# RMSNorm epsilon folded into the squared-sum pass through an extra x column, and the first shift reduction split into two halves fed by two loads

A Trainium2 kernel in raw Bass, reviewed for correctness before it was run.

## The reference

~~~python
import jax, jax.numpy as jnp
from jax import lax
import numpy as np
D_MODEL = 1024
BATCH = 1
SEQ = 512
DEPTH = 1
D_MIX = D_MODEL
D_ATTN = D_MIX // 2
D_CONV = D_MIX - D_ATTN
N_HEADS = 8
HEAD_DIM = D_ATTN // N_HEADS
CONV_WIDTH = 3
MOBA_BLOCK = 256
MOBA_TOPK = 3
Q_CHUNK = 64
ROPE_THETA = 10000.0
EPS = 1e-6
NEG = -1e30
kernel_name = "hymba_moba_shortconv_adaln_block"
def rmsnorm(x, g):
    xf = x.astype(jnp.float32)
    y = xf * lax.rsqrt(jnp.mean(xf * xf, axis=-1, keepdims=True) + EPS)
    return (y * g.astype(jnp.float32)).astype(x.dtype)
def rope(t, positions):
    half = HEAD_DIM // 2
    inv_freq = ROPE_THETA ** (-jnp.arange(half, dtype=jnp.float32) / half)
    ang = positions.astype(jnp.float32)[..., None] * inv_freq
    cos = jnp.cos(ang)[:, :, None, :]
    sin = jnp.sin(ang)[:, :, None, :]
    t1 = t[..., :half].astype(jnp.float32)
    t2 = t[..., half:].astype(jnp.float32)
    out = jnp.concatenate([t1 * cos - t2 * sin, t2 * cos + t1 * sin], axis=-1)
    return out.astype(t.dtype)
def moba_attention(q, k, v):
    B, H, S, Dh = q.shape
    nb = -(-S // MOBA_BLOCK)
    s_pad = nb * MOBA_BLOCK
    pad = [(0, 0), (0, 0), (0, s_pad - S), (0, 0)]
    q = jnp.pad(q, pad)
    k = jnp.pad(k, pad)
    v = jnp.pad(v, pad)
    kb = k.reshape(B, H, nb, MOBA_BLOCK, Dh)
    vb = v.reshape(B, H, nb, MOBA_BLOCK, Dh)
    scale = Dh ** -0.5
    n_sel = min(MOBA_TOPK, nb - 1)
    k_mean = jnp.mean(kb.astype(jnp.float32), axis=3)
    n_chunks = s_pad // Q_CHUNK
    q_chunks = q.reshape(B, H, n_chunks, Q_CHUNK, Dh).transpose(2, 0, 1, 3, 4)
    b_ix = jnp.arange(B)[:, None, None]
    h_ix = jnp.arange(H)[None, :, None]
    blk_ids = jnp.arange(nb)
    def chunk(args):
        ci, qc = args
        q_pos = ci * Q_CHUNK + jnp.arange(Q_CHUNK)
        own = (ci * Q_CHUNK) // MOBA_BLOCK
        k_own = lax.dynamic_index_in_dim(kb, own, axis=2, keepdims=False)
        v_own = lax.dynamic_index_in_dim(vb, own, axis=2, keepdims=False)
        k_pos = own * MOBA_BLOCK + jnp.arange(MOBA_BLOCK)
        logit_own = jnp.einsum('bhqd,bhld->bhql', qc, k_own,
                               preferred_element_type=jnp.float32) * scale
        logit_own = jnp.where(k_pos[None, :] <= q_pos[:, None], logit_own, NEG)
        if n_sel == 0:
            p_own = jax.nn.softmax(logit_own, axis=-1).astype(v.dtype)
            return jnp.einsum('bhql,bhld->bhqd', p_own, v_own)
        gate = jnp.einsum('bhqd,bhnd->bhqn', qc.astype(jnp.float32), k_mean)
        gate = jnp.where(blk_ids < own, gate, NEG)
        _, sel = lax.top_k(gate, n_sel)
        valid = sel < own
        sel_flat = sel.reshape(B, H, Q_CHUNK * n_sel)
        k_sel = kb[b_ix, h_ix, sel_flat].reshape(B, H, Q_CHUNK, n_sel, MOBA_BLOCK, Dh)
        v_sel = vb[b_ix, h_ix, sel_flat].reshape(B, H, Q_CHUNK, n_sel, MOBA_BLOCK, Dh)
        logit_past = jnp.einsum('bhqd,bhqnld->bhqnl', qc, k_sel,
                                preferred_element_type=jnp.float32) * scale
        logit_past = jnp.where(valid[..., None], logit_past, NEG)
        logit_past = logit_past.reshape(B, H, Q_CHUNK, n_sel * MOBA_BLOCK)
        logits = jnp.concatenate([logit_past, logit_own], axis=-1)
        p = jax.nn.softmax(logits, axis=-1).astype(v.dtype)
        p_past = p[..., :n_sel * MOBA_BLOCK].reshape(B, H, Q_CHUNK, n_sel, MOBA_BLOCK)
        p_own = p[..., n_sel * MOBA_BLOCK:]
        return (jnp.einsum('bhqnl,bhqnld->bhqd', p_past, v_sel)
                + jnp.einsum('bhql,bhld->bhqd', p_own, v_own))
    out = lax.map(chunk, (jnp.arange(n_chunks), q_chunks))
    out = out.transpose(1, 2, 0, 3, 4).reshape(B, H, s_pad, Dh)
    return out[:, :, :S]
def short_gated_conv(b_gate, c_gate, h, w_conv):
    u = c_gate * h
    y = lax.conv_general_dilated(
        u, w_conv[:, None, :], window_strides=(1,), padding=[(CONV_WIDTH - 1, 0)],
        dimension_numbers=('NWC', 'WIO', 'NWC'), feature_group_count=u.shape[-1])
    return b_gate * y
def setup_inputs(seed: int = 0) -> dict:
    key = jax.random.key(seed)
    ks = jax.random.split(key, 13)
    d_in_cols = 4 * D_ATTN + 4 * D_CONV
    x = jax.random.normal(ks[0], (BATCH, SEQ, D_MODEL), jnp.float32)
    c = jax.random.normal(ks[1], (BATCH, D_MODEL), jnp.float32)
    offsets = jax.random.randint(ks[2], (BATCH, 1), 0, 1024, dtype=jnp.int32)
    positions = jnp.arange(SEQ, dtype=jnp.int32)[None, :] + offsets
    w_ada = jax.random.normal(ks[3], (D_MODEL, 3 * D_MODEL), jnp.float32) * (0.5 * D_MODEL ** -0.5)
    b_ada = 0.01 * jax.random.normal(ks[4], (3 * D_MODEL,), jnp.float32)
    g_norm = 1.0 + 0.02 * jax.random.normal(ks[5], (D_MODEL,), jnp.float32)
    w_in = jax.random.normal(ks[6], (D_MODEL, d_in_cols), jnp.float32) * D_MODEL ** -0.5
    w_conv = jax.random.normal(ks[7], (CONV_WIDTH, D_CONV), jnp.float32) * CONV_WIDTH ** -0.5
    g_attn_out = 1.0 + 0.02 * jax.random.normal(ks[8], (D_ATTN,), jnp.float32)
    g_conv_out = 1.0 + 0.02 * jax.random.normal(ks[9], (D_CONV,), jnp.float32)
    w_out = jax.random.normal(ks[10], (D_MIX, D_MODEL), jnp.float32) * D_MIX ** -0.5
    g_final = 1.0 + 0.02 * jax.random.normal(ks[11], (D_MODEL,), jnp.float32)
    return {"x": x, "c": c, "positions": positions, "w_ada": w_ada, "b_ada": b_ada,
            "g_norm": g_norm, "w_in": w_in, "w_conv": w_conv, "g_attn_out": g_attn_out,
            "g_conv_out": g_conv_out, "w_out": w_out, "g_final": g_final}
def reference(x, c, positions, w_ada, b_ada, g_norm, w_in, w_conv, g_attn_out,
              g_conv_out, w_out, g_final):
    B, S, _ = x.shape
    splits = [D_ATTN, 2 * D_ATTN, 3 * D_ATTN, 4 * D_ATTN,
              4 * D_ATTN + D_CONV, 4 * D_ATTN + 2 * D_CONV, 4 * D_ATTN + 3 * D_CONV]
    for _ in range(DEPTH):
        mod = jax.nn.silu(c) @ w_ada + b_ada
        shift, scale, gate = jnp.split(mod, 3, axis=-1)
        h = rmsnorm(x, g_norm) * (1.0 + scale[:, None, :]) + shift[:, None, :]
        proj = h @ w_in
        q, k, v, z_attn, b_g, c_g, h_c, z_conv = jnp.split(proj, splits, axis=-1)
        q = rope(q.reshape(B, S, N_HEADS, HEAD_DIM), positions).transpose(0, 2, 1, 3)
        k = rope(k.reshape(B, S, N_HEADS, HEAD_DIM), positions).transpose(0, 2, 1, 3)
        v = v.reshape(B, S, N_HEADS, HEAD_DIM).transpose(0, 2, 1, 3)
        y_attn = moba_attention(q, k, v).transpose(0, 2, 1, 3).reshape(B, S, D_ATTN)
        y_attn = rmsnorm(y_attn, g_attn_out) * jax.nn.silu(z_attn)
        y_conv = short_gated_conv(b_g, c_g, h_c, w_conv)
        y_conv = rmsnorm(y_conv, g_conv_out) * jax.nn.silu(z_conv)
        y = jnp.concatenate([y_attn, y_conv], axis=-1) @ w_out
        x = x + gate[:, None, :] * y
    return rmsnorm(x, g_final)
_drawn_inputs = setup_inputs
def setup_inputs(seed=0):
    import zlib
    import numpy as np
    out = dict(_drawn_inputs(seed))
    spreads = {}
    factors = {'b_ada': 6.272, 'g_norm': 7.543, 'g_attn_out': 8.0, 'g_conv_out': 8.0, 'g_final': 2.824}
    for name, (base, spread) in spreads.items():
        noise = np.random.default_rng([zlib.crc32(name.encode()), seed]).standard_normal(out[name].shape)
        drawn = base * np.exp(spread * noise) if base else spread * noise
        out[name] = __import__('jax').numpy.asarray(drawn.astype(out[name].dtype))
    for name, factor in factors.items():
        out[name] = (out[name] * factor).astype(out[name].dtype)
    return out
~~~

## The kernel before

This version passed the check below.

Parts that the change does not touch are left out, as marked.

~~~python
import concourse.bass as bass
from concourse import mybir
from contextlib import ExitStack
F32 = mybir.dt.float32
F32R = mybir.dt.float32r
I32 = mybir.dt.int32
ALU = mybir.AluOpType
ACT = mybir.ActivationFunctionType
AX = mybir.AxisListType
P = 128
BANK = 512
HD = 64
TAPS = 3
EPS = 1e-6
MASKED = 1e30
PI = 3.141592653589793
TWO_PI_INV = 1.0 / (2.0 * PI)
ROUND = 1.5 * 2.0 ** 23
PI_BELOW = 3.1415925
C_B, C_GN, C_GA, C_GC, C_WC, C_SIGN, C_INVF, C_POS, N_PRM = 0, 24, 32, 36, 40, 52, 64, 96, 100
UNITS = ["H0", "B0", "Q1", "K1", "ZC0", "ZA0", "C1", "H1", "B1", "ZC1", "Q2", "K2", "ZA1",
         "C2", "H2", "B2", "Q3", "K3", "ZC2", "C3", "H3", "B3", "ZC3", "ZA2", "ZA3"]
U = {name: n for n, name in enumerate(UNITS)}
NU = len(UNITS)
W_CONV0, W_ATTN0, NSLOT = NU, NU + 4, NU + 8
HEAD_W = 896
# ... lines 27 to 35 left out
def build(nc, x, xcols_d, c, prm_d, ada0_d, ada_d, whead_d, wslots_d, gfin_d, out):
    S, D = x.shape
    KT, TT, NP = D // P, S // P, 4
    assert S == BANK and KT == 8 and TT == 4 and D == 2 * BANK
    NADA = KT + 4
    NT = 2
    XW = NT * P
    S_AT = {3: 0, 2: 512, 0: 896, 1: 1024}
    T_AT = {0: 0, 1: 512, 3: 896, 2: 1024}
    S_ORDER = [2, 0, 3, 1]
    TRI = 1280
    SB, TB = [2 * BANK, 5 * BANK], 5 * BANK
    V_BANK = [3, 4, 5, 6]
    PIECES = [(0, 0, 512, 5), (0, 512, 1024, 6), (1, 0, 512, 7), (1, 512, 1024, 4), (2, 0, 512, 1),
              (2, 512, 1024, 0), (3, 0, 512, 2), (3, 512, 768, 3), (3, 768, 1024, 5)]
    gate_d = nc.dram_tensor("gate_row", [P, KT], F32, kind="Internal").ap()
    CONV = PIECES[:7] + [(3, 512, 1024, 3)]
    NC = len(CONV)
    with ExitStack() as ctx:
        cursor = [(nc.sbuf_base + 31) // 32 * 32]
        def at(name, offset, shape, dt=F32):
            return nc.alloc_sbuf_tensor_at(name, [P, *shape], dt, offset=offset)
        def room(size):
# ... lines 59 to 66 left out
        def sem(name):
            return ctx.enter_context(nc.semaphore(name))
# ... lines 69 to 74 left out
        w_hi = [at(f"w_hi{i}", base + 8192 * i, [D], F32R) for i in range(6)]
        w_lo = [at(f"w_lo{i}", base + 8192 * i + 4096, [D], F32R) for i in range(6)]
        raw = [sb(f"raw{i}", [D]) for i in range(3)]
        base = cursor[0]
        cos_t, sin_t = sb("cos_t", [S]), sb("sin_t", [S])
        rows = at("rows", base + 6144, [S])
        m1, m2 = sb("m1", [S]), sb("m2", [S])
        rq, rk = sb("rq", [S]), sb("rk", [S])
        qd = sb("qd", [2, S], F32R)
        x2 = at("x2", base, [TT, D])
        ang, turns = at("ang", base + 4096, [TT, 32]), at("turns", base + 4096 + 512, [TT, 32])
        posf = at("posf", base + 4096 + 1024, [TT])
        sin_k, cos_k = at("sin_k", base + 8192, [TT, P]), at("cos_k", base + 10240, [TT, P])
        qt = sb("qt", [2, S], F32R)
        base = cursor[0]
        kd = sb("kd", [2, S], F32R)
        om = at("om", base, [2, BANK])
        base = cursor[0]
        kt = sb("kt", [2, S], F32R)
        h32 = at("h32", base, [2, S])
        sq_junk = at("sq_junk", base + 2048, [BANK])
        base = cursor[0]
        v2 = sb("v2", [TT, 8, P], F32R)
        xt = at("xt", base, [TT, D])
        ya_hi, ya_lo = at("ya_hi", base, [NP, S], F32R), at("ya_lo", base + 8192, [NP, S], F32R)
        probs = [sb(f"probs{h}", [TRI]) for h in range(2)]
        pt_hi, pt_lo = sb("pt_hi", [TRI], F32R), sb("pt_lo", [TRI], F32R)
        base = cursor[0]
        cz, zc, yc = sb("cz", [S]), sb("zc", [S]), sb("yc", [S])
        xc = at("xc", base, [2, S])
        u = sb("u", [S + TAPS - 1])
        base = cursor[0]
        yc_hi, yc_lo = sb("yc_hi", [NP, S], F32R), sb("yc_lo", [NP, S], F32R)
        yc_raw, ya_raw = sb("yc_raw", [NP, S]), sb("ya_raw", [NP, S])
        ada = [at(f"ada{i}", base + 8192 * i, [2, D]) for i in range(4)]
        base = cursor[0]
        ytmp, za = sb("ytmp", [S]), sb("za", [S])
        crow = at("crow", base, [D])
        sq = sb("sq", [2, S])
        base = cursor[0]
        sqsum = sb("sqsum", [2, S])
        x_junk = at("x_junk", base, [D])
        mask = sb("mask", [S])
        ident, ones = sb("ident", [P]), sb("ones", [P])
        base = cursor[0]
        gate = sb("gate", [D])
        mod_junk = at("mod_junk", base, [D])
        base = cursor[0]
        gfin = sb("gfin", [D])
        c_bc = at("c_bc", base, [D])
        prm = sb("prm", [N_PRM])
        gs, sh, b1 = sb("gs", [KT]), sb("sh", [KT]), sb("b1", [KT])
        acc = sb("acc", [KT])
        gcol = sb("gcol", [KT])
        ssx, ssx_e, rstd = sb("ssx", [TT]), sb("ssx_e", [TT]), sb("rstd", [TT])
        nhalf = sb("nhalf", [8])
        rmin, psums, prec = sb("rmin", [8]), sb("psums", [8]), sb("prec", [8])
        sqy, ssy, rsy = sb("sqy", [2, TT]), sb("ssy", [2, TT]), sb("rsy", [2, TT])
        ss2, fin_e, fin = sb("ss2", [16]), sb("fin_e", [TT]), sb("fin", [TT])
        assert cursor[0] <= nc.sbuf_usable_end, (cursor[0], nc.sbuf_usable_end)
        ps = ctx.enter_context(nc.psum_tensor("ps", [P, 8 * BANK], F32))
        def bank(b, lo=0, hi=BANK, p0=0, p1=P):
            return ps[p0:p1, b * BANK + lo:b * BANK + hi]
        c_in, prm_in, gfin_in = sem("c_in"), sem("prm_in"), sem("gfin_in")
        x_in = [sem(f"x_in{m}") for m in range(TT)]
        xc_in = [sem(f"xc_in{j}") for j in range(NT, KT)]
        hw0_in, rows_tr, rows_ok, x_col = sem("hw0_in"), sem("rows_tr"), sem("rows_ok"), sem("x_col")
        a01_in = [sem(f"a01_in{i}") for i in range(4)]
        ada_in = [sem(f"ada_in{i}") for i in range(4)]
        raw_in = [sem(f"raw_in{i}") for i in range(3)]
        x2_in, out_done = [sem(f"x2_in{m}") for m in range(TT)], sem("out_done")
        out_left = sem("out_left")
        pool_step, ident_ok, mask_ok, ones_ok, u0_ok = (sem("pool_step"), sem("ident_ok"), sem("mask_ok"),
                                                        sem("ones_ok"), sem("u0_ok"))
        c_silu, cb_out, cb_ok = sem("c_silu"), sem("cb_out"), sem("cb_ok")
        x_sq, x_rstd, x_norm, x_norm3, x_tr = sem("x_sq"), sem("x_rstd"), sem("x_norm"), sem("x_norm3"), sem("x_tr")
        angle, trig_k, trig_tr, trig_ok = sem("angle"), sem("trig_k"), sem("trig_tr"), sem("trig_ok")
        mod_step, mod_ok, b1_ok = sem("mod_step"), sem("mod_ok"), sem("b1_ok")
        h_ok, hhi_ok, hlo_ok = sem("h_ok"), sem("hhi_ok"), sem("hlo_ok")
        hhi_half = sem("hhi_half")
        hw_hi0, hw_hi, hw_lo, chunk_done, head_out = sem("hw_hi0"), sem("hw_hi"), sem("hw_lo"), sem("chunk_done"), sem("head_out")
        s_hi, s_lo, unit_out = sem("s_hi"), sem("s_lo"), sem("unit_out")
        v_hi, v_lo = sem("v_hi"), sem("v_lo")
        rope_m, rope_r, q_split, k_split, qk_lo = (sem("rope_m"), sem("rope_r"), sem("q_split"), sem("k_split"),
                                                   sem("qk_lo"))
        dup_q, dup_k = sem("dup_q"), sem("dup_k")
        scores, row_min, exps, rec_ok, p_norm = sem("scores"), sem("row_min"), sem("exps"), sem("rec_ok"), sem("p_norm")
        p_tr, p_hi, p_lo, pv_out = sem("p_tr"), sem("p_hi"), sem("p_lo"), sem("pv_out")
        y_tmp, y_attn, za_ok, ya_gated = sem("y_tmp"), sem("y_attn"), sem("za_ok"), sem("ya_gated")
        c_copy, u_ok, tap_ok, y_conv = sem("c_copy"), sem("u_ok"), sem("tap_ok"), sem("y_conv")
        zc_ok, yc_gated = sem("zc_ok"), sem("yc_gated")
        READ_BY = {"C": c_copy, "H": u_ok, "B": y_conv, "ZC": zc_ok, "ZA": za_ok}
        sq_ok = [sem("sqc_ok"), sem("sqa_ok")]
        sq_add = [sem("sqc_add"), sem("sqa_add")]
        ssq_out, ssq_read, ssq_ok, rs_ok = sem("ssq_out"), sem("ssq_read"), sem("ssq_ok"), sem("rs_ok")
        y_hi, yc_low_ok, ya_low_ok = sem("y_hi"), sem("yc_low_ok"), sem("ya_low_ok")
        gate_out, gate_in, w_gated = sem("gate_out"), sem("gate_in"), sem("w_gated")
        acc_out, om_ok, x2_ok, x2_sq, x2_g = [sem("acc_conv"), sem("acc_attn")], sem("om_ok"), sem("x2_ok"), sem("x2_sq"), sem("x2_g")
        part_ok, x2_left = sem("part_ok"), sem("x2_left")
        fin_sum, fin_rs, fin_left, fin_right = sem("fin_sum"), sem("fin_rs"), sem("fin_left"), sem("fin_right")
        def x_columns(j):
            return xc[:, j - NT] if j < 4 else xt[:, j - 4, BANK:]
        def raw_place(r):
            return raw[r % 3], raw_in[r % 3], 16 * (r // 3 + 1)
        def slot_place(n):
            if n >= W_ATTN0:
                return wa_hi[:, n - W_ATTN0, :], wa_lo[:, n - W_ATTN0, :]
            i = (n + 4) % 6
            return w_hi[i][:, :], w_lo[i][:, :]
        def emptied(n):
            kind, p = UNITS[n][:-1], int(UNITS[n][-1])
            if kind in "QK":
                return rope_m, 2 * p + (2 if kind == "K" else 1)
            return READ_BY[kind], p + 1
        def ada_place(j):
            i = j % 4 if j < KT else j % 2
            before = [jj for jj in range(2, j) if (jj % 4 if jj < KT else jj % 2) == i]
            return ada[i], ada_in[i], 16 * (len(before) + 1)
        def group(g):
            return (yc_raw, yc_hi, yc_lo) if g == 0 else (ya_raw, ya_hi, ya_lo)
        pieces = two_pi_pieces(6, 2.0 ** -40)
        angle_steps = 1 + 2 + len(pieces) + 3
        block = ctx.enter_context(nc.Block())
        @block.sync
        def _(sp):
            def load_raw(r, src, wide):
                dst, arrived, _ = raw_place(r)
                if 3 <= r < KT + 3:
                    sp.wait_ge(hw_lo, r - 2)
                elif r >= KT + 3:
                    sp.wait_ge(s_lo, r - KT - 2)
                sp.dma_start(dst[:, 0:wide], src).then_inc(arrived, 16)
            def load_ada(j):
                dst, arrived, _ = ada_place(j)
                if j >= 4:
                    sp.wait_ge(mod_step, 2 * ((j - 4 if j < 10 else j - 2) + 1))
                sp.dma_start(dst[:, :, :], ada_d[j - 1]).then_inc(arrived, 16)
            sp.dma_start(prm[:, :], prm_d).then_inc(prm_in, 16)
            for m in range(TT):
                sp.dma_start(xt[:, m, :], x[m * P:(m + 1) * P, :]).then_inc(x_in[m], 16)
            for two in range(2):
                sp.dma_start(ada[0][:, two, :], ada0_d[two]).then_inc(a01_in[two], 16)
            sp.dma_start(raw[0][:, 0:BANK], whead_d[0][:, 0:BANK]).then_inc(hw0_in, 16)
            sp.dma_start(raw[0][:, BANK:HEAD_W], whead_d[0][:, BANK:HEAD_W]).then_inc(raw_in[0], 16)
            for j in range(KT):
                if j:
                    load_raw(j, whead_d[j], HEAD_W)
                if NT <= j + 1 < KT:
                    if j + 1 == 4:
                        sp.wait_ge(x_sq, TT)
                    sp.dma_start(x_columns(j + 1), xcols_d[:, j + 1 - NT, :]).then_inc(xc_in[j + 1 - NT], 16)
                if j == 0:
                    for two in range(2):
                        sp.dma_start(ada[1][:, two, :], ada_d[0][:, two, :]).then_inc(a01_in[2 + two], 16)
                elif j + 1 < KT:
                    load_ada(j + 1)
            def heads_together(dst, src, done):
# ... lines 232 to 243 left out
            for n in range(NSLOT):
# ... lines 245 to 251 left out
                if n == 20:
                    sp.wait_ge(mod_step, 2 * NADA)
                    sp.dma_start(gate_d, gcol[:, :]).then_inc(gate_out, 16)
                if n == W_ATTN0:
# ... lines 256 to 258 left out
                if n == NU - 1:
                    sp.wait_ge(gate_out, 16)
                    sp.dma_start(gate[:, :], gate_d.rearrange("p k -> (p k)").partition_broadcast(P)).then_inc(gate_in, 16)
                    sp.wait_ge(mod_step, 2 * NADA)
                    sp.dma_start(gfin[:, :], gfin_d.partition_broadcast(P)).then_inc(gfin_in, 16)
            for m in range(TT - 1):
# ... lines 265 to 267 left out
            m = TT - 1
            for i, lo in enumerate((BANK, BANK + 2 * P)):
                sp.wait_ge(fin_right, TT + i)
                sp.dma_start(out[m * P:(m + 1) * P, lo:lo + 2 * P], x2[:, m, lo:lo + 2 * P]).then_inc(out_done, 16)
            sp.wait_ge(out_done, 16 * (TT + 1))
            sp.wait_ge(out_left, 32)
        @block.scalar
        def _(act):
            nc.scalar.dma_start(crow[0:1, :], c).then_inc(c_in, 16)
            act.wait_ge(c_in, 16)
            nc.scalar.activation(crow[0:1, :], crow[0:1, :], ACT.Silu).then_inc(c_silu, 1)
            def square_x(m):
                act.wait_ge(x_in[m], 16)
                if m:
                    act.wait_ge(x_sq, m)
                nc.scalar.activation(x_junk[:, :], xt[:, m, :], ACT.Square, scale=D ** -0.5,
                                     accum_out=ssx[:, m:m + 1]).then_inc(x_sq, 1)
            def head_w(j):
                src, arrived, count = raw_place(j)
                act.wait_ge(arrived, count)
                if j >= 4:
                    act.wait_ge(chunk_done, j - 3)
                nc.scalar.activation(w_hi[j % 4][:, 0:HEAD_W], src[:, 0:HEAD_W], ACT.Copy).then_inc(hw_hi, 1)
            def slot(n):
                src, arrived, count = raw_place(KT + n)
                act.wait_ge(arrived, count)
                if 2 <= n < 5:
                    act.wait_ge(chunk_done, n + 3)
                elif n == 5:
                    act.wait_ge(head_out, 7)
                elif n >= W_ATTN0:
                    act.wait_ge(unit_out, NU)
                    act.wait_ge(w_gated, n - W_ATTN0 + 1)
                elif n >= 6:
                    act.wait_ge(unit_out, n - 5)
                nc.scalar.activation(slot_place(n)[0], src[:, :], ACT.Copy).then_inc(s_hi, 1)
# ... lines 304 to 314 left out
            act.wait_ge(trig_tr, 1)
            nc.scalar.activation(sin_t[:, :], bank(2), ACT.Copy, scale=prm[:, C_SIGN:C_SIGN + 1]).then_inc(trig_ok, 1)
            act.wait_ge(trig_tr, 2)
            nc.scalar.activation(cos_t[:, :], bank(3), ACT.Copy).then_inc(trig_ok, 1)
            act.wait_ge(x_rstd, TT)
            scale_last_x(0, P)
            for j in range(KT):
                if j:
                    head_w(j)
                act.wait_ge(mod_step, 2 * j + 1)
                nc.scalar.activation(gs[:, j:j + 1], acc[:, j:j + 1], ACT.Identity, scale=prm[:, C_GN + j:C_GN + j + 1],
                                     bias=b1[:, j:j + 1]).then_inc(mod_ok, 1)
                act.wait_ge(mod_ok, j + 1)
                act.wait_ge(mod_step, 2 * j + 2)
                if j < NT:
                    act.wait_ge(x_tr, j + 1)
                    xs = bank(0)
                else:
                    act.wait_ge(x_col, j - NT + 1)
                    xs = x_columns(j)
                if j >= 2:
                    act.wait_ge(hlo_ok, j - 1)
                if j == 0:
                    half = S // 2
                    nc.scalar.activation(h_hi[:, j, 0:half], bank(0, 0, half), ACT.Identity, scale=gs[:, j:j + 1],
                                         bias=sh[:, j:j + 1]).then_inc(hhi_half, 1)
                    nc.scalar.activation(h_hi[:, j, half:], bank(0, half), ACT.Identity, scale=gs[:, j:j + 1],
                                         bias=sh[:, j:j + 1]).then_inc(hhi_ok, 1)
                else:
                    nc.scalar.activation(h_hi[:, j], xs, ACT.Identity, scale=gs[:, j:j + 1],
                                         bias=sh[:, j:j + 1]).then_inc(hhi_ok, 1)
                nc.scalar.activation(h32[:, j % 2], xs, ACT.Identity, scale=gs[:, j:j + 1],
                                     bias=sh[:, j:j + 1]).then_inc(h_ok, 1)
                if j == 0:
                    scale_last_x(P, XW)
                if j >= KT - 2:
                    slot(j - (KT - 2))
            def q_high(p):
                act.wait_ge(rope_r, 2 * p + 1)
                act.wait_ge(dup_q, 64 * p)
                nc.scalar.activation(qt[:, 0], rq[:, :], ACT.Copy, scale=-(HD ** -0.5)).then_inc(q_split, 1)
            def k_high(p):
                act.wait_ge(rope_r, 2 * p + 2)
# ... lines 358 to 392 left out
            def square_y(g, p):
# ... lines 394 to 399 left out
                if p >= 2:
                    act.wait_ge(sq_add[g], p - 1)
                nc.scalar.activation(sqsum[:, g] if p == 0 else sq[:, g], src, ACT.Square).then_inc(sq_ok[g], 1)
            def y_high(g, p):
                if g == 0:
                    act.wait_ge(yc_gated, p + 1)
                    act.wait_ge(mod_step, 2 * NADA)
                else:
                    act.wait_ge(ya_gated, p + 1)
# ... lines 409 to 504 left out
            def square_out(e):
                m, lo, hi, _ = PIECES[e]
                act.wait_ge(x2_ok, NC + e + 1)
                if e:
                    act.wait_ge(x2_sq, e)
                nc.scalar.activation(sq_junk[:, 0:hi - lo], x2[:, m, lo:hi], ACT.Square, scale=D ** -0.5,
                                     accum_out=ss2[:, e:e + 1]).then_inc(x2_sq, 1)
            def scale_left(m):
                act.wait_ge(fin_rs, m + 1)
                act.wait_ge(x2_g, m + 1)
                nc.scalar.activation(x2[:, m, 0:BANK], x2[:, m, 0:BANK], ACT.Copy,
                                     scale=fin[:, m:m + 1]).then_inc(fin_left, 1)
            for e in range(len(PIECES) - 1):
                square_out(e)
                if e in (3, 5, 7):
                    scale_left((e - 3) // 2)
            m = TT - 1
            act.wait_ge(fin_rs, m + 1)
            act.wait_ge(x2_left, 1)
            for lo in (0, 2 * P):
                nc.scalar.activation(x2[:, m, lo:lo + 2 * P], om[:, 0, lo:lo + 2 * P], ACT.Copy, scale=fin[:, m:m + 1]
                                     ).then_inc(fin_left, 1)
            for i, lo in enumerate((0, 2 * P)):
                act.wait_ge(fin_left, TT + i)
                nc.scalar.dma_start(out[m * P:(m + 1) * P, lo:lo + 2 * P], x2[:, m, lo:lo + 2 * P]).then_inc(out_left, 16)
        @block.gpsimd
        def _(pool):
            nc.gpsimd.memset(ident[:, :], 0.0).then_inc(pool_step, 1)
            nc.gpsimd.memset(mask[:, :], 0.0).then_inc(pool_step, 1)
            nc.gpsimd.memset(nhalf[:, :], -0.5).then_inc(pool_step, 1)
            pool.wait_ge(pool_step, 1)
            nc.gpsimd.affine_select(out=ident[:, :], in_=ident[:, :], compare_op=ALU.not_equal, fill=1.0, base=0,
                                    pattern=[[-1, P]], channel_multiplier=1).then_inc(ident_ok, 1)
            pool.wait_ge(pool_step, 3)
            nc.gpsimd.affine_select(out=mask[:, S - P:S], in_=mask[:, S - P:S], compare_op=ALU.is_ge, fill=MASKED,
                                    base=0, pattern=[[-1, P]], channel_multiplier=1).then_inc(mask_ok, 1)
            for m in range(TT):
                pool.wait_ge(x_sq, m + 1)
                nc.gpsimd.tensor_scalar(ssx_e[:, m:m + 1], ssx[:, m:m + 1], EPS, None, ALU.add).then_inc(pool_step, 1)
                pool.wait_ge(pool_step, 4 + m)
                nc.gpsimd.tensor_tensor(rstd[:, m:m + 1], ssx_e[:, m:m + 1], nhalf[:, 0:1], ALU.pow
                                        ).then_inc(x_rstd, 1)
            src, arrived, count = raw_place(0)
            for lo, hi in ((0, BANK), (BANK, HEAD_W)):
                if lo:
                    pool.wait_ge(arrived, count)
                else:
                    pool.wait_ge(hw0_in, 16)
                nc.gpsimd.tensor_copy(w_hi[0][:, lo:hi], src[:, lo:hi]).then_inc(hw_hi0, 1)
            def slot(n):
                src = raw_place(KT + n)[0]
                hi, lo = slot_place(n)
                pool.wait_ge(s_hi, n + 1)
                nc.gpsimd.tensor_tensor(lo, src[:, :], hi.bitcast(F32), ALU.subtract).then_inc(s_lo, 1)
            def add_square(g, p):
                pool.wait_ge(sq_ok[g], p + 1)
                if p >= 2:
                    pool.wait_ge(sq_add[g], p - 1)
                nc.gpsimd.tensor_tensor(sqsum[:, g], sqsum[:, g], sq[:, g], ALU.add).then_inc(sq_add[g], 1)
            def y_rstd(g):
                pool.wait_ge(ssq_ok, g + 1)
                nc.gpsimd.tensor_tensor(rsy[:, g, :], ssy[:, g, :], nhalf[:, 0:TT], ALU.pow).then_inc(rs_ok, 1)
            def y_low(p):
                pool.wait_ge(y_hi, p + 1)
                nc.gpsimd.tensor_tensor(yc_lo[:, p], yc_raw[:, p], yc_hi[:, p].bitcast(F32), ALU.subtract
                                        ).then_inc(yc_low_ok, 1)
            pool.wait_ge(hlo_ok, KT)
            for n in range(12):
                slot(n)
# ... lines 574 to 606 left out
            for m in range(TT):
                if m < TT - 1:
                    pool.wait_ge(x2_sq, 2 * m + 1)
                    if m == 0:
                        pool.wait_ge(gfin_in, 16)
                    nc.gpsimd.tensor_tensor(x2[:, m, 0:BANK], x2[:, m, 0:BANK], gfin[:, 0:BANK], ALU.mult
                                            ).then_inc(x2_g, 1)
                pool.wait_ge(fin_sum, m + 1)
                nc.gpsimd.tensor_tensor(fin[:, m:m + 1], fin_e[:, m:m + 1], nhalf[:, 0:1], ALU.pow
                                        ).then_inc(fin_rs, 1)
        @block.vector
        def _(dve):
# ... lines 619 to 626 left out
            nc.vector.scalar_tensor_tensor(out=b1[:, :], in0=prm[:, C_B + KT:C_B + 2 * KT], scalar=1.0,
                                           in1=prm[:, C_GN:C_GN + KT], op0=ALU.add, op1=ALU.mult).then_inc(b1_ok, 1)
            nc.vector.tensor_copy(posf[:, :], prm[:, C_POS:C_POS + TT].bitcast(I32)).then_inc(b1_ok, 1)
            dve.wait_ge(b1_ok, 2)
            for m in range(TT):
# ... lines 632 to 635 left out
            for piece in pieces:
                step(nc.vector.scalar_tensor_tensor(out=ang[:, :, :], in0=turns[:, :, :], scalar=-piece,
                                                    in1=ang[:, :, :], op0=ALU.mult, op1=ALU.add))
            step(nc.vector.tensor_scalar(ang[:, :, :], ang[:, :, :], PI_BELOW, -PI_BELOW, ALU.min, ALU.max))
            step(nc.vector.scalar_tensor_tensor(out=turns[:, :, :], in0=ang[:, :, :], scalar=-1.0,
                                                in1=ang[:, :, :], op0=ALU.mult, op1=ALU.min))
            nc.vector.tensor_scalar(turns[:, :, :], turns[:, :, :], PI / 2, None, ALU.add).then_inc(angle, 1)
            def mod_half(j, two):
                if j < 2:
                    src = ada[j]
                    dve.wait_ge(a01_in[2 * j + two], 16)
                    if j == 0:
                        dve.wait_ge(cb_ok, 2)
                else:
                    src, arrived, count = ada_place(j)
                    dve.wait_ge(arrived, count)
                junk = crow if j < KT and two else mod_junk
                if j >= KT:
                    dve.wait_ge(mod_step, 2 * j + two)
                elif j:
                    dve.wait_ge(mod_step, 2 * j + two - 1)
                elif two:
                    dve.wait_ge(mod_step, 1)
                if j < KT and two == 0:
                    to, first = acc[:, j:j + 1], 0.0
                elif j < KT:
                    to, first = sh[:, j:j + 1], prm[:, C_B + j:C_B + j + 1]
                else:
                    at = 2 * (j - KT) + two
                    to, first = gcol[:, at:at + 1], prm[:, C_B + 2 * KT + at:C_B + 2 * KT + at + 1]
                dve.tensor_tensor_reduce(junk[:, :], src[:, two, :], c_bc[:, :], 1.0, first, ALU.mult, ALU.add,
                                         to).then_inc(mod_step, 1)
            def scale_x(m):
                dve.wait_ge(x_rstd, m + 1)
                nc.vector.tensor_scalar(xt[:, m, 0:XW], xt[:, m, 0:XW], rstd[:, m:m + 1], None, ALU.mult).then_inc(x_norm, 1)
            def copy_c_half(i):
                dve.wait_ge(cb_out, i + 1)
                nc.vector.tensor_copy(c_bc[:, i * BANK:(i + 1) * BANK], bank(4 + i)).then_inc(cb_ok, 1)
            scale_x(0)
            copy_c_half(0)
            scale_x(1)
            copy_c_half(1)
            scale_x(2)
            mod_half(0, 0)
            mod_half(0, 1)
            dve.wait_ge(rows_tr, 1)
            nc.vector.tensor_copy(rows[:, :], bank(1)).then_inc(rows_ok, 1)
            def scale_columns(j):
                dve.wait_ge(xc_in[j - NT], 16)
                if j == NT:
                    dve.wait_ge(rows_ok, 1)
                nc.vector.tensor_tensor(x_columns(j), x_columns(j), rows[:, :], ALU.mult).then_inc(x_col, 1)
            for j in range(KT):
                if j >= 2:
                    for two in range(2):
                        mod_half(j, two)
                dve.wait_ge(hw_hi if j else hw_hi0, j if j else 2)
                nc.vector.tensor_tensor(w_lo[j % 4][:, 0:HEAD_W], raw_place(j)[0][:, 0:HEAD_W],
                                        w_hi[j % 4][:, 0:HEAD_W].bitcast(F32), ALU.subtract).then_inc(hw_lo, 1)
                if j == 0:
                    mod_half(1, 0)
                if NT <= j + 1 < KT:
                    scale_columns(j + 1)
                dve.wait_ge(hhi_ok, j + 1)
# ... lines 700 to 704 left out
            def rope(name):
# ... lines 706 to 721 left out
                nc.vector.tensor_tensor(m2[0:64, :], bank(b, p0=64, p1=128), sin_t[64:128, :], ALU.mult)
                nc.vector.tensor_tensor(m2[64:128, :], bank(b, p0=0, p1=64), sin_t[0:64, :], ALU.mult).then_inc(rope_m, 1)
                dve.wait_ge(rope_m, count + 1)
                nc.vector.tensor_tensor(to[:, :], m1[:, :], m2[:, :], ALU.add).then_inc(rope_r, 1)
            def q_low(p):
                dve.wait_ge(q_split, p + 1)
# ... lines 728 to 741 left out
            def conv_taps(p):
                dve.wait_ge(c_copy, p + 1)
                dve.wait_ge(unit_out, U[f"H{p}"] + 1)
                if p == 0:
                    dve.wait_ge(u0_ok, 1)
                nc.vector.tensor_tensor(u[:, TAPS - 1:], cz[:, :], bank(U[f"H{p}"] % 2), ALU.mult).then_inc(u_ok, 1)
                dve.wait_ge(u_ok, p + 1)
                if p:
# ... lines 750 to 759 left out
            def conv_out(p):
                dve.wait_ge(tap_ok, 3 * p + 3)
                dve.wait_ge(unit_out, U[f"B{p}"] + 1)
                nc.vector.tensor_tensor(yc[:, :], yc[:, :], bank(U[f"B{p}"] % 2), ALU.mult).then_inc(y_conv, 1)
            def conv_gated(p):
                dve.wait_ge(zc_ok, p + 1)
                dve.wait_ge(y_conv, p + 1)
                nc.vector.scalar_tensor_tensor(out=yc_raw[:, p], in0=yc[:, :], scalar=prm[:, C_GC + p:C_GC + p + 1],
                                               in1=zc[:, :], op0=ALU.mult, op1=ALU.mult).then_inc(yc_gated, 1)
            def least(p, h):
                if p == 0 and h == 0:
# ... lines 771 to 773 left out
                for n, i in enumerate(S_ORDER):
# ... lines 775 to 778 left out
                    dve.tensor_tensor_reduce(probs[h][:, a:a + w], mask[:, S - w:S], ps[:, SB[h] + a:SB[h] + a + w], 1.0,
                                             3.0e38, ALU.add, ALU.min, rmin[:, e:e + 1]).then_inc(row_min, 1)
            def normalise(p, h):
                dve.wait_ge(exps, 8 * p + 4 * h + 4)
# ... lines 783 to 794 left out
            def join_halves(p, h):
                dve.wait_ge(y_tmp, 2 * p + h + 1)
                a, b = 64 * h, 64 * h + 64
                nc.vector.tensor_tensor(ya_raw[a:b, p], ytmp[a:b, :], bank(2 + h, p0=a, p1=b), ALU.add).then_inc(y_attn, 1)
            def attn_gated(p):
                dve.wait_ge(za_ok, p + 1)
                dve.wait_ge(sq_ok[1], p + 1)
                dve.wait_ge(y_attn, 2 * p + 2)
                nc.vector.scalar_tensor_tensor(out=ya_raw[:, p], in0=ya_raw[:, p], scalar=prm[:, C_GA + p:C_GA + p + 1],
                                               in1=za[:, :], op0=ALU.mult, op1=ALU.mult).then_inc(ya_gated, 1)
            def y_sums(g):
                dve.wait_ge(ssq_out, g + 1)
# ... lines 807 to 812 left out
            def gate_rows(n):
                src, arrived, count = raw_place(KT + n)
                dve.wait_ge(arrived, count)
                if n == W_ATTN0:
                    dve.wait_ge(gate_in, 16)
                nc.vector.tensor_tensor(src[:, :], src[:, :], gate[:, :], ALU.mult).then_inc(w_gated, 1)
            rope("Q0")
            rope("K0")
# ... lines 821 to 899 left out
            def residual(g, e):
# ... lines 901 to 906 left out
                if g == 0:
# ... lines 908 to 910 left out
                    nc.vector.scalar_tensor_tensor(out=o, in0=bank(b, 0, hi - lo), scalar=rsy[:, g, m:m + 1],
                                                   in1=gate[:, lo:hi], op0=ALU.mult, op1=ALU.mult).then_inc(om_ok, 1)
                    dve.wait_ge(om_ok, e + 1)
                    nc.vector.tensor_tensor(x2[:, m, lo:hi], x2[:, m, lo:hi], o, ALU.add).then_inc(x2_ok, 1)
                else:
                    dve.wait_ge(x2_ok, NC)
                    nc.vector.scalar_tensor_tensor(out=x2[:, m, lo:hi], in0=bank(b, 0, hi - lo), scalar=rsy[:, g, m:m + 1],
                                                   in1=x2[:, m, lo:hi], op0=ALU.mult, op1=ALU.add).then_inc(x2_ok, 1)
            for p in range(3):
                y_low(p)
# ... lines 921 to 929 left out
            def sum_out(m):
                e = 2 * m
                dve.wait_ge(x2_sq, e + 2)
                nc.vector.tensor_scalar(fin_e[:, m:m + 1], ss2[:, e:e + 1], ss2[:, e + 1:e + 2], EPS,
                                        ALU.add, ALU.add).then_inc(fin_sum, 1)
            def scale_right(m):
                dve.wait_ge(fin_rs, m + 1)
                if m == 0:
                    dve.wait_ge(gfin_in, 16)
                nc.vector.scalar_tensor_tensor(out=x2[:, m, BANK:], in0=x2[:, m, BANK:], scalar=fin[:, m:m + 1],
                                               in1=gfin[:, BANK:], op0=ALU.mult, op1=ALU.mult).then_inc(fin_right, 1)
            for e in range(len(PIECES)):
                if e == 8:
                    dve.wait_ge(x2_sq, 8)
                    nc.vector.tensor_scalar(ss2[:, 12:13], ss2[:, 6:7], ss2[:, 7:8], EPS, ALU.add, ALU.add).then_inc(part_ok, 1)
                residual(1, e)
                if e in (2, 4, 6):
# ... lines 947 to 949 left out
                if e == 6:
                    dve.wait_ge(x2_ok, NC + 7)
                    nc.vector.tensor_tensor(om[:, 0, :], x2[:, 3, 0:BANK], gfin[:, 0:BANK], ALU.mult).then_inc(x2_left, 1)
            m, lo, hi, _ = PIECES[-1]
            dve.wait_ge(part_ok, 1)
            dve.wait_ge(x2_ok, NC + len(PIECES))
            dve.tensor_tensor_reduce(om[:, 1, 0:hi - lo], x2[:, m, lo:hi], x2[:, m, lo:hi], 1.0 / D, ss2[:, 12:13], ALU.mult,
                                     ALU.add, fin_e[:, m:m + 1]).then_inc(fin_sum, 1)
            dve.wait_ge(fin_rs, TT)
            for lo in (BANK, BANK + 2 * P):
                nc.vector.scalar_tensor_tensor(out=x2[:, m, lo:lo + 2 * P], in0=x2[:, m, lo:lo + 2 * P], scalar=fin[:, m:m + 1],
                                               in1=gfin[:, lo:lo + 2 * P], op0=ALU.mult, op1=ALU.mult).then_inc(fin_right, 1)
        @block.tensor
        def _(pe):
# ... lines 964 to 983 left out
            def x_tile(j):
                if j:
                    pe.wait_ge(h_ok, j)
                for m in range(TT):
                    if j == 0:
# ... lines 989 to 993 left out
                        else:
                            keep_warm(2 * P)
                            keep_warm(P)
                            pe.wait_ge(x_rstd, TT)
                            for i in range(TT):
                                ins = nc.tensor.transpose(bank(1, i * P, (i + 1) * P),
# ... lines 1000 to 1211 left out
_INS = ["x", "c", "positions", "w_ada", "b_ada", "g_norm", "w_in", "w_conv", "g_attn_out", "g_conv_out",
        "w_out", "g_final"]
def host_layout(v):
    import numpy as np
    D, A = 1024, 512
# ... lines 1217 to 1252 left out
def kernel(**inputs):
# ... lines 1254 to 1259 left out
    for name, a in given:
        a = np.ascontiguousarray(a)
        arrays[f"in_{name}"] = a
        args.append(nc.dram_tensor(f"in_{name}", a.shape, mybir.dt.from_np(a.dtype), kind="ExternalInput").ap())
    args.append(nc.dram_tensor("out_0", inputs["x"].shape[1:], F32, kind="ExternalOutput").ap())
# ... lines 1265 to 1268 left out
~~~

## The change

The change shortens the start of the kernel. An extra column of `xt` holds sqrt(EPS·D), so the ScalarE Square pass with its accumulator gives mean(x²)+EPS directly, and the GpSimd add per row tile goes away. The second half of the first adaLN weight tile is loaded as two column halves. VectorE can then start the first partial shift reduction when half the data is in and chain the second reduction from `sh_part`.

~~~diff
--- before.py
+++ after.py
@@ -94,9 +94,9 @@
         h32 = at("h32", base, [2, S])
         sq_junk = at("sq_junk", base + 2048, [BANK])
         base = cursor[0]
         v2 = sb("v2", [TT, 8, P], F32R)
-        xt = at("xt", base, [TT, D])
+        xt = at("xt", base, [TT, D + 16])
         ya_hi, ya_lo = at("ya_hi", base, [NP, S], F32R), at("ya_lo", base + 8192, [NP, S], F32R)
         probs = [sb(f"probs{h}", [TRI]) for h in range(2)]
         pt_hi, pt_lo = sb("pt_hi", [TRI], F32R), sb("pt_lo", [TRI], F32R)
         base = cursor[0]
@@ -112,9 +112,9 @@
         crow = at("crow", base, [D])
         sq = sb("sq", [2, S])
         base = cursor[0]
         sqsum = sb("sqsum", [2, S])
-        x_junk = at("x_junk", base, [D])
+        x_junk = at("x_junk", base - 32, [D + 1])
         mask = sb("mask", [S])
         ident, ones = sb("ident", [P]), sb("ones", [P])
         base = cursor[0]
         gate = sb("gate", [D])
@@ -125,9 +125,10 @@
         prm = sb("prm", [N_PRM])
         gs, sh, b1 = sb("gs", [KT]), sb("sh", [KT]), sb("b1", [KT])
         acc = sb("acc", [KT])
         gcol = sb("gcol", [KT])
-        ssx, ssx_e, rstd = sb("ssx", [TT]), sb("ssx_e", [TT]), sb("rstd", [TT])
+        ssx, rstd = sb("ssx", [TT]), sb("rstd", [TT])
+        sh_part = sb("sh_part", [1])
         nhalf = sb("nhalf", [8])
         rmin, psums, prec = sb("rmin", [8]), sb("psums", [8]), sb("prec", [8])
         sqy, ssy, rsy = sb("sqy", [2, TT]), sb("ssy", [2, TT]), sb("rsy", [2, TT])
         ss2, fin_e, fin = sb("ss2", [16]), sb("fin_e", [TT]), sb("fin", [TT])
@@ -149,8 +150,9 @@
         c_silu, cb_out, cb_ok = sem("c_silu"), sem("cb_out"), sem("cb_ok")
         x_sq, x_rstd, x_norm, x_norm3, x_tr = sem("x_sq"), sem("x_rstd"), sem("x_norm"), sem("x_norm3"), sem("x_tr")
         angle, trig_k, trig_tr, trig_ok = sem("angle"), sem("trig_k"), sem("trig_tr"), sem("trig_ok")
         mod_step, mod_ok, b1_ok = sem("mod_step"), sem("mod_ok"), sem("b1_ok")
+        eps_ok, sh_part_ok = sem("eps_ok"), sem("sh_part_ok")
         h_ok, hhi_ok, hlo_ok = sem("h_ok"), sem("hhi_ok"), sem("hlo_ok")
         hhi_half = sem("hhi_half")
         hw_hi0, hw_hi, hw_lo, chunk_done, head_out = sem("hw_hi0"), sem("hw_hi"), sem("hw_lo"), sem("chunk_done"), sem("head_out")
         s_hi, s_lo, unit_out = sem("s_hi"), sem("s_lo"), sem("unit_out")
@@ -172,9 +174,9 @@
         acc_out, om_ok, x2_ok, x2_sq, x2_g = [sem("acc_conv"), sem("acc_attn")], sem("om_ok"), sem("x2_ok"), sem("x2_sq"), sem("x2_g")
         part_ok, x2_left = sem("part_ok"), sem("x2_left")
         fin_sum, fin_rs, fin_left, fin_right = sem("fin_sum"), sem("fin_rs"), sem("fin_left"), sem("fin_right")
         def x_columns(j):
-            return xc[:, j - NT] if j < 4 else xt[:, j - 4, BANK:]
+            return xc[:, j - NT] if j < 4 else xt[:, j - 4, BANK:D]
         def raw_place(r):
             return raw[r % 3], raw_in[r % 3], 16 * (r // 3 + 1)
         def slot_place(n):
             if n >= W_ATTN0:
@@ -210,11 +212,13 @@
                     sp.wait_ge(mod_step, 2 * ((j - 4 if j < 10 else j - 2) + 1))
                 sp.dma_start(dst[:, :, :], ada_d[j - 1]).then_inc(arrived, 16)
             sp.dma_start(prm[:, :], prm_d).then_inc(prm_in, 16)
             for m in range(TT):
-                sp.dma_start(xt[:, m, :], x[m * P:(m + 1) * P, :]).then_inc(x_in[m], 16)
-            for two in range(2):
-                sp.dma_start(ada[0][:, two, :], ada0_d[two]).then_inc(a01_in[two], 16)
+                sp.dma_start(xt[:, m, 0:D], x[m * P:(m + 1) * P, :]).then_inc(x_in[m], 16)
+            sp.dma_start(ada[0][:, 0, :], ada0_d[0]).then_inc(a01_in[0], 16)
+            for i in range(2):
+                part = slice(i * BANK, (i + 1) * BANK)
+                sp.dma_start(ada[0][:, 1, part], ada0_d[1][:, part]).then_inc(a01_in[1], 16)
             sp.dma_start(raw[0][:, 0:BANK], whead_d[0][:, 0:BANK]).then_inc(hw0_in, 16)
             sp.dma_start(raw[0][:, BANK:HEAD_W], whead_d[0][:, BANK:HEAD_W]).then_inc(raw_in[0], 16)
             for j in range(KT):
                 if j:
@@ -279,9 +283,11 @@
             def square_x(m):
                 act.wait_ge(x_in[m], 16)
                 if m:
                     act.wait_ge(x_sq, m)
-                nc.scalar.activation(x_junk[:, :], xt[:, m, :], ACT.Square, scale=D ** -0.5,
+                else:
+                    act.wait_ge(eps_ok, 1)
+                nc.scalar.activation(x_junk[:, :], xt[:, m, 0:D + 1], ACT.Square, scale=D ** -0.5,
                                      accum_out=ssx[:, m:m + 1]).then_inc(x_sq, 1)
             def head_w(j):
                 src, arrived, count = raw_place(j)
                 act.wait_ge(arrived, count)
@@ -528,8 +534,9 @@
                 act.wait_ge(fin_left, TT + i)
                 nc.scalar.dma_start(out[m * P:(m + 1) * P, lo:lo + 2 * P], x2[:, m, lo:lo + 2 * P]).then_inc(out_left, 16)
         @block.gpsimd
         def _(pool):
+            nc.gpsimd.memset(xt[:, :, D:D + 1], (EPS * D) ** 0.5).then_inc(eps_ok, 1)
             nc.gpsimd.memset(ident[:, :], 0.0).then_inc(pool_step, 1)
             nc.gpsimd.memset(mask[:, :], 0.0).then_inc(pool_step, 1)
             nc.gpsimd.memset(nhalf[:, :], -0.5).then_inc(pool_step, 1)
             pool.wait_ge(pool_step, 1)
@@ -539,12 +546,9 @@
             nc.gpsimd.affine_select(out=mask[:, S - P:S], in_=mask[:, S - P:S], compare_op=ALU.is_ge, fill=MASKED,
                                     base=0, pattern=[[-1, P]], channel_multiplier=1).then_inc(mask_ok, 1)
             for m in range(TT):
                 pool.wait_ge(x_sq, m + 1)
-                nc.gpsimd.tensor_scalar(ssx_e[:, m:m + 1], ssx[:, m:m + 1], EPS, None, ALU.add).then_inc(pool_step, 1)
-                pool.wait_ge(pool_step, 4 + m)
-                nc.gpsimd.tensor_tensor(rstd[:, m:m + 1], ssx_e[:, m:m + 1], nhalf[:, 0:1], ALU.pow
-                                        ).then_inc(x_rstd, 1)
+                nc.gpsimd.tensor_tensor(rstd[:, m:m + 1], ssx[:, m:m + 1], nhalf[:, 0:1], ALU.pow).then_inc(x_rstd, 1)
             src, arrived, count = raw_place(0)
             for lo, hi in ((0, BANK), (BANK, HEAD_W)):
                 if lo:
                     pool.wait_ge(arrived, count)
@@ -653,10 +657,8 @@
                 if j >= KT:
                     dve.wait_ge(mod_step, 2 * j + two)
                 elif j:
                     dve.wait_ge(mod_step, 2 * j + two - 1)
-                elif two:
-                    dve.wait_ge(mod_step, 1)
                 if j < KT and two == 0:
                     to, first = acc[:, j:j + 1], 0.0
                 elif j < KT:
                     to, first = sh[:, j:j + 1], prm[:, C_B + j:C_B + j + 1]
@@ -676,9 +678,16 @@
             scale_x(1)
             copy_c_half(1)
             scale_x(2)
             mod_half(0, 0)
-            mod_half(0, 1)
+            dve.wait_ge(mod_step, 1)
+            dve.wait_ge(a01_in[1], 16)
+            dve.tensor_tensor_reduce(crow[:, 0:BANK], ada[0][:, 1, 0:BANK], c_bc[:, 0:BANK], 1.0, prm[:, C_B:C_B + 1], ALU.mult,
+                                     ALU.add, sh_part[:, 0:1]).then_inc(sh_part_ok, 1)
+            dve.wait_ge(sh_part_ok, 1)
+            dve.wait_ge(a01_in[1], 32)
+            dve.tensor_tensor_reduce(crow[:, BANK:], ada[0][:, 1, BANK:], c_bc[:, BANK:], 1.0, sh_part[:, 0:1], ALU.mult,
+                                     ALU.add, sh[:, 0:1]).then_inc(mod_step, 1)
             dve.wait_ge(rows_tr, 1)
             nc.vector.tensor_copy(rows[:, :], bank(1)).then_inc(rows_ok, 1)
             def scale_columns(j):
                 dve.wait_ge(xc_in[j - NT], 16)
~~~

## The check

The check is the build for the chip, then a run in the instruction-level simulator with its race detector on. The run must end, and the outputs must be finite and agree with the reference within bounds. The ways it can end:

A. it passes
B. a data race: two accesses to the same memory (SBUF, PSUM or DRAM) that nothing orders, a PSUM bank conflict among them
C. a semaphore race: a wait that different increments can meet, or an increment or clear that is not ordered with a wait and can change what the wait sees
D. deadlock or hang: instructions wait on each other for ever, whether the build finds the cycle, the simulator stops, or the run times out
E. NaN or inf turns up in an output or on the way
F. wrong values: finite, but they differ from the reference by more than the check allows
G. a read of memory that was never written or still holds another tile's data, or an access out of bounds
H. the build refuses the kernel: no space, an operand or instruction that the hardware rules do not allow, or a check of the builder such as low-precision accumulation
I. the chip stops the program with an error

## The review, before the run

**Epsilon column.** `memset(xt[:, :, D:D + 1], (EPS * D) ** 0.5)` squared under `scale=D ** -0.5` adds exactly EPS, so `ssx` equals the old `ssx_e`. ScalarE waits `eps_ok` at m = 0 and later tiles follow in its stream. The x loads write `0:D`, disjoint from column 1024. Columns 1025 to 1039 are never written, and the shown readers stop at 1025 or earlier. Safe.

**Size of `xt`.** It is now 4·1040·4 = 16640 bytes over the 16384 of `v2`, so 256 bytes fall in `probs0`. Row 3 from column 976 lies there, including part of `x_columns(7)`. `probs0` is first written by `least`, after scores, which need every projection chunk and so every `h_hi`/`h32` read of `xt`. The later `v2` and `ya_hi` writes are ordered the same way. Safe.

**`x_junk`.** It spans base−32 to base+4068, inside the last 32 bytes of `sq` plus `sqsum` (4096 bytes). It does not reach `mask`, which GpSimd fills early. ScalarE writes `sq` much later, after `act.wait_ge(x_rstd, TT)`, which follows all `x_sq`. `crow` ends where `sq` begins. Safe.

**GpSimd counts.** `pool_step` now ends at 3 instead of 7. The visible waits ask for 1 and 3, and `nhalf` is covered by the wait for 3. `x_rstd` still rises once per m. Safe unless an unseen line waits for more.

**`mod_step`, `crow`, `sh_part`.** `mod_half(0, 0)` gives 1 and the second partial reduction gives 2, so later waits keep their meaning. `crow` is free after `cb_ok` reaches 2. The chain through `sh_part` is guarded by `sh_part_ok`. The bias enters once, through `prm[:, C_B:C_B + 1]`. The sum order changes only in rounding.

**SBUF space.** `sh_part` replaces `ssx_e`, and the enlarged `xt` and `x_junk` are placed with `at`, so the cursor should not grow.

**`a01_in[1]`, the place that deserves the least trust.** It used to receive one load and one wait for 16. Now the loop issues two loads back to back, both with `.then_inc(a01_in[1], 16)`, and nothing on the sync queue waits between them. VectorE does `dve.wait_ge(a01_in[1], 16)`, reads `ada[0][:, 1, 0:BANK]`, and only afterwards waits for 32.

A DMA's 16 is a count of up to sixteen engine completions. The Trainium skill, in "DMA: Bandwidth & Descriptors", says completion is not FIFO per issuing engine, and that two in-flight DMAs on one semaphore can fill each other's count. Both tiles have 128 partitions, so each load spreads over 16 engines. Ten increments from the first load and six from the second already satisfy the wait, with columns 0 to 511 missing on six engines' partitions.

The wait for 32 is sound as a total but comes after the first read. No other line covers that read: `mod_step` reaching 1 follows `a01_in[0]`, not the first half-load.

The rest of the kernel avoids this. `x_in`, `xc_in` and `x2_in` have one semaphore per load, and `hw0_in` is separate from `raw_in[0]` for the two halves of `raw[0]`. Semaphores used again, such as `raw_in` and `ada_in`, reissue only after the earlier data was consumed. `out_done` and `out_left` are waited on only at their totals. Each half needs its own semaphore.

In the simulator the values may come out right, but the race detector should object to a wait at 16 that either load can meet. The same hole is also an unordered read of `ada[0]`, so a data-race report is possible.

Chances: A 10%, B 8%, C 76%, D 1%, E 1%, F 1%, G 1%, H 1%, I 1%.

Forecast: C

## The result

The version failed with a semaphore race.

~~~text
SemaphoreRace: DVE (I-1000) waits for semaphore $118 a01_in1 >= 16, which can be met by SP (I-150) (incremented it to 16) and also by SP (I-151) (incremented it to 32): on hardware the wait may pass after either.
~~~

## The repair

A later version passed the same check. Against the failing version:

~~~diff
--- before.py
+++ after.py
@@ -145,19 +145,19 @@
         raw_in = [sem(f"raw_in{i}") for i in range(3)]
         x2_in, out_done = [sem(f"x2_in{m}") for m in range(TT)], sem("out_done")
         out_left = sem("out_left")
         pool_step, ident_ok, mask_ok, ones_ok, u0_ok = (sem("pool_step"), sem("ident_ok"), sem("mask_ok"),
                                                         sem("ones_ok"), sem("u0_ok"))
         c_silu, cb_out, cb_ok = sem("c_silu"), sem("cb_out"), sem("cb_ok")
         x_sq, x_rstd, x_norm, x_norm3, x_tr = sem("x_sq"), sem("x_rstd"), sem("x_norm"), sem("x_norm3"), sem("x_tr")
         angle, trig_k, trig_tr, trig_ok = sem("angle"), sem("trig_k"), sem("trig_tr"), sem("trig_ok")
         mod_step, mod_ok, b1_ok = sem("mod_step"), sem("mod_ok"), sem("b1_ok")
-        eps_ok, sh_part_ok = sem("eps_ok"), sem("sh_part_ok")
+        eps_ok, shift_in, sh_part_ok = sem("eps_ok"), sem("shift_in"), sem("sh_part_ok")
         h_ok, hhi_ok, hlo_ok = sem("h_ok"), sem("hhi_ok"), sem("hlo_ok")
         hhi_half = sem("hhi_half")
         hw_hi0, hw_hi, hw_lo, chunk_done, head_out = sem("hw_hi0"), sem("hw_hi"), sem("hw_lo"), sem("chunk_done"), sem("head_out")
         s_hi, s_lo, unit_out = sem("s_hi"), sem("s_lo"), sem("unit_out")
         v_hi, v_lo = sem("v_hi"), sem("v_lo")
         rope_m, rope_r, q_split, k_split, qk_lo = (sem("rope_m"), sem("rope_r"), sem("q_split"), sem("k_split"),
                                                    sem("qk_lo"))
         dup_q, dup_k = sem("dup_q"), sem("dup_k")
         scores, row_min, exps, rec_ok, p_norm = sem("scores"), sem("row_min"), sem("exps"), sem("rec_ok"), sem("p_norm")
@@ -211,19 +211,19 @@
                 if j >= 4:
                     sp.wait_ge(mod_step, 2 * ((j - 4 if j < 10 else j - 2) + 1))
                 sp.dma_start(dst[:, :, :], ada_d[j - 1]).then_inc(arrived, 16)
             sp.dma_start(prm[:, :], prm_d).then_inc(prm_in, 16)
             for m in range(TT):
                 sp.dma_start(xt[:, m, 0:D], x[m * P:(m + 1) * P, :]).then_inc(x_in[m], 16)
             sp.dma_start(ada[0][:, 0, :], ada0_d[0]).then_inc(a01_in[0], 16)
             for i in range(2):
                 part = slice(i * BANK, (i + 1) * BANK)
-                sp.dma_start(ada[0][:, 1, part], ada0_d[1][:, part]).then_inc(a01_in[1], 16)
+                sp.dma_start(ada[0][:, 1, part], ada0_d[1][:, part]).then_inc((a01_in[1], shift_in)[i], 16)
             sp.dma_start(raw[0][:, 0:BANK], whead_d[0][:, 0:BANK]).then_inc(hw0_in, 16)
             sp.dma_start(raw[0][:, BANK:HEAD_W], whead_d[0][:, BANK:HEAD_W]).then_inc(raw_in[0], 16)
             for j in range(KT):
                 if j:
                     load_raw(j, whead_d[j], HEAD_W)
                 if NT <= j + 1 < KT:
                     if j + 1 == 4:
                         sp.wait_ge(x_sq, TT)
                     sp.dma_start(x_columns(j + 1), xcols_d[:, j + 1 - NT, :]).then_inc(xc_in[j + 1 - NT], 16)
@@ -678,19 +678,19 @@
             scale_x(1)
             copy_c_half(1)
             scale_x(2)
             mod_half(0, 0)
             dve.wait_ge(mod_step, 1)
             dve.wait_ge(a01_in[1], 16)
             dve.tensor_tensor_reduce(crow[:, 0:BANK], ada[0][:, 1, 0:BANK], c_bc[:, 0:BANK], 1.0, prm[:, C_B:C_B + 1], ALU.mult,
                                      ALU.add, sh_part[:, 0:1]).then_inc(sh_part_ok, 1)
             dve.wait_ge(sh_part_ok, 1)
-            dve.wait_ge(a01_in[1], 32)
+            dve.wait_ge(shift_in, 16)
             dve.tensor_tensor_reduce(crow[:, BANK:], ada[0][:, 1, BANK:], c_bc[:, BANK:], 1.0, sh_part[:, 0:1], ALU.mult,
                                      ALU.add, sh[:, 0:1]).then_inc(mod_step, 1)
             dve.wait_ge(rows_tr, 1)
             nc.vector.tensor_copy(rows[:, :], bank(1)).then_inc(rows_ok, 1)
             def scale_columns(j):
                 dve.wait_ge(xc_in[j - NT], 16)
                 if j == NT:
                     dve.wait_ge(rows_ok, 1)
                 nc.vector.tensor_tensor(x_columns(j), x_columns(j), rows[:, :], ALU.mult).then_inc(x_col, 1)
~~~

## Which parts matter

Each of these was run through the same check:

- only the part of the repair at lines 154 to 154 (from `eps_ok, sh_part_ok = sem("eps_ok"), sem("sh_part_ok")`) of the failing version: failed with a semaphore race, as before
- the repair without its part at lines 220 to 220 (from `sp.dma_start(ada[0][:, 1, part], ada0_d[1][:, part]).then_inc(a01_in[1`) of the failing version: failed with a semaphore race, as before
- the repair without its part at lines 687 to 687 (from `dve.wait_ge(a01_in[1], 32)`) of the failing version: deadlocked ("DeadlockException: Deadlock detected! / simulate(): machine quiescent with 44 timeline(s) still parked — deadlock: /   core 0 I-1003: parked on SemWait { wait: SyncWait { sync_type: semaphore, id: 118, ant_name: Some("a01_in1"), wait_mode: sem_ge_imm, wait_value: Some(32), wait_reg: None }, receive_overhead_ns: 7 }")

## Why

The fault is in how the two half loads of the first shift weights are signalled. The sync engine runs the loop `for i in range(2):` and each trip issues `sp.dma_start(ada[0][:, 1, part], ada0_d[1][:, part]).then_inc(a01_in[1], 16)`. Nothing on that queue waits between the trips, so both loads can be in flight together and both raise `a01_in[1]`, to a total of 32.

VectorE then executes `dve.wait_ge(a01_in[1], 16)`, reads `ada[0][:, 1, 0:BANK]`, and only afterwards executes `dve.wait_ge(a01_in[1], 32)`. The first wait is meant to say that columns 0 to 511 have landed. It really says that sixteen increments have arrived, from either load or from a mixture of both.

The message describes this wait. `a01_in[1]` has exactly two increments in the printed code, the trips i = 0 and i = 1. SP issues them in that order, so I-150 (to 16) is i = 0 and I-151 (to 32) is i = 1. The only printed wait for 16 on this semaphore is the one before the first reduction: `mod_half(0, 0)` uses `a01_in[0]`, and the j = 1 halves use `a01_in[2]` and `a01_in[3]`. I-1000 is therefore that wait, or the reduction that carries it. The checker does not accept the issue order of the loads as their completion order.

The repair gives the second half a semaphore of its own. At line 220 the increments become `(a01_in[1], shift_in)[i]`, and at line 687 the second wait becomes `dve.wait_ge(shift_in, 16)`. Line 154 only creates `shift_in`. Each semaphore now receives one load's 16, so each wait for 16 means that one load is complete. This removes the ambiguity itself, and the overlap of the first reduction with the second load is kept.

The runs of parts agree:

- With line 154 alone, the race remains, because no increment has moved.
- Without line 220, the race remains, because both loads still raise `a01_in[1]`. In that variant nothing raises `shift_in`, so its wait could never pass either. The result given is the race.
- Without line 687, the machine deadlocks. In code order, SP issues both loads early and VectorE reaches `dve.wait_ge(a01_in[1], 32)` later, between the two reductions. `a01_in[1]` gets only 16, and the other 16 go to `shift_in`, which nothing waits on. The message shows I-1003 parked on `a01_in1` with wait value 32. No engine holds the missing increments back; they do not exist.

Lines 220 and 687 are thus needed together, and line 154 supplies the name they use.

The epsilon column, the enlarged `xt` and `x_junk`, the removed GpSimd add and the `sh_part` chain have nothing to do with the failure. The passing version keeps them all.

Moving the wait for 32 ahead of the first reduction and dropping the wait for 16 should also be sound, at the cost of the overlap (not run). The evidence does not settle whether the simulated values would have been right, or whether a data race on `ada[0]` would also have been reported.

## On a chip

Yes, harm is possible: the first reduction could read columns 0 to 511 before they have landed on some partitions and leave a wrong `sh[:, 0:1]` with no error. This rests on the Trainium skill page "DMA: Bandwidth & Descriptors", which says two in-flight DMAs on one semaphore can fill each other's count and reports stale partitions seen on trn2 in one test program. No run of this kernel on a chip is shown.

## The review in hindsight

The review was right in both the letter and the place. The deciding step was to count the increments on `a01_in[1]` against its two waits: "Now the loop issues two loads back to back, both with `.then_inc(a01_in[1], 16)`, and nothing on the sync queue waits between them." It then noted that VectorE reads the first half before the wait for 32, and checked that `mod_step` covers only the earlier load.

It also compared the change with the kernel's own habit. It cited one semaphore per load in `x_in`, and `hw0_in` kept apart from `raw_in[0]` for the two halves of `raw[0]`. Its remedy, "Each half needs its own semaphore", is what the repair does.

Its remark that a data-race report was possible was not borne out as the first failure. The shown message names only the semaphore race.

## What to carry to other kernels

When one load is split into pieces so that work can start on the first, give each piece in flight its own semaphore. A wait for part of a shared total does not say which piece has arrived, even when one engine issued the pieces in order; a wait for the whole total, where nothing else raises that semaphore, says that all of them have. Change the increment and its matching wait together, because here moving the increment without the wait turned the race into a deadlock.
